# A change to a kernel

A Trainium2 kernel in raw Bass. Each change is traced through the code before it is run; then its result is given, and at the end why.

## The inputs

From the reference program:

~~~python
D_MODEL = 1024
BATCH = 1
SEQ = 1024
DEPTH = 2
DEC_BATCH = 8
DEC_SEQ = 8
PAST_LEN = 1024
PAGE_SIZE = 128
N_A_LAYERS = DEPTH // 2
N_B_LAYERS = DEPTH - N_A_LAYERS
N_HEADS = 16
HEAD_DIM = D_MODEL // N_HEADS
CONV_WIDTH = 3
D_FF = -(-8 * D_MODEL // (3 * 256)) * 256
PLE_DIM = 256
Q_BLOCK = 128
EPS = 1e-6
FORGET_BIAS_INIT = 3.0
kernel_name = "yoco_shortconv_forgetting_attn_step"
_drawn_inputs = setup_inputs
def setup_inputs(seed: int = 0) -> dict:
    key = jax.random.key(seed)
    ks = jax.random.split(key, 28)
    n_pages = PAST_LEN // PAGE_SIZE
    n_used = DEC_BATCH * n_pages
    n_pool = n_used + n_used // 4
    def nrm(k, shape, scale):
        return jax.random.normal(k, shape, jnp.float32) * scale
    return {
        'x_prompt': nrm(ks[0], (BATCH, SEQ, D_MODEL), 1.0),
        'x_sample': nrm(ks[1], (DEC_BATCH, DEC_SEQ, D_MODEL), 1.0),
        'state_conv': nrm(ks[2], (N_A_LAYERS, DEC_BATCH, CONV_WIDTH - 1, D_MODEL), 1.0),
        'cache_k': nrm(ks[3], (n_pool, PAGE_SIZE, N_HEADS, HEAD_DIM), 1.0),
        'cache_v': nrm(ks[4], (n_pool, PAGE_SIZE, N_HEADS, HEAD_DIM), 1.0),
        'cache_logf': jax.nn.log_sigmoid(FORGET_BIAS_INIT + nrm(ks[5], (n_pool, PAGE_SIZE, N_HEADS), 1.0)),
        'page_table': jax.random.permutation(ks[6], n_pool)[:n_used].reshape(DEC_BATCH, n_pages).astype(jnp.int32),
        'p_prompt': nrm(ks[7], (DEPTH, BATCH, SEQ, PLE_DIM), 1.0),
        'p_sample': nrm(ks[8], (DEPTH, DEC_BATCH, DEC_SEQ, PLE_DIM), 1.0),
        'norm_g': 1.0 + nrm(ks[9], (DEPTH, 4, D_MODEL), 0.02),
        'w_in': nrm(ks[10], (N_A_LAYERS, D_MODEL, 3 * D_MODEL), D_MODEL ** -0.5),
        'w_conv': nrm(ks[11], (N_A_LAYERS, CONV_WIDTH, D_MODEL), CONV_WIDTH ** -0.5),
        'w_out': nrm(ks[12], (N_A_LAYERS, D_MODEL, D_MODEL), D_MODEL ** -0.5),
        'g_kv': 1.0 + nrm(ks[13], (D_MODEL,), 0.02),
        'w_k': nrm(ks[14], (D_MODEL, D_MODEL), D_MODEL ** -0.5),
        'w_v': nrm(ks[15], (D_MODEL, D_MODEL), D_MODEL ** -0.5),
        'w_f': nrm(ks[16], (D_MODEL, N_HEADS), D_MODEL ** -0.5),
        'b_f': FORGET_BIAS_INIT + nrm(ks[17], (N_HEADS,), 0.1),
        'w_q': nrm(ks[18], (N_B_LAYERS, D_MODEL, D_MODEL), D_MODEL ** -0.5),
        'w_o': nrm(ks[19], (N_B_LAYERS, D_MODEL, D_MODEL), D_MODEL ** -0.5),
        'w_gate': nrm(ks[20], (DEPTH, D_MODEL, D_FF), D_MODEL ** -0.5),
        'w_up': nrm(ks[21], (DEPTH, D_MODEL, D_FF), D_MODEL ** -0.5),
        'w_down': nrm(ks[22], (DEPTH, D_FF, D_MODEL), D_FF ** -0.5),
        'w_ple': nrm(ks[23], (DEPTH, PLE_DIM, D_MODEL), PLE_DIM ** -0.5),
        'w_ple_gate': nrm(ks[24], (DEPTH, D_MODEL, D_MODEL), D_MODEL ** -0.5),
    }
def setup_inputs(seed=0):
    import zlib
    import numpy as np
    out = dict(_drawn_inputs(seed))
    spreads = {}
    factors = {'g_kv': 2.74}
    for name, (base, spread) in spreads.items():
        noise = np.random.default_rng([zlib.crc32(name.encode()), seed]).standard_normal(out[name].shape)
        drawn = base * np.exp(spread * noise) if base else spread * noise
        out[name] = __import__('jax').numpy.asarray(drawn.astype(out[name].dtype))
    for name, factor in factors.items():
        out[name] = (out[name] * factor).astype(out[name].dtype)
    return out
~~~

## The kernel

This version passes the check below. Parts that the changes do not touch are left out, as marked.

~~~python
from contextlib import ExitStack
import concourse.bass as bass
from concourse import mybir
F32 = mybir.dt.float32
F32R = mybir.dt.float32r
I32 = mybir.dt.int32
ALU = mybir.AluOpType
ACT = mybir.ActivationFunctionType
AX_X = mybir.AxisListType.X
ds = bass.ds
P = 128
D = 1024
C = D // P
SEQ = 1024
NB, NQ = 8, 8
NS = NB * NQ
T = SEQ + NS
H, DH = 16, 64
# ... lines 19 to 24 left out
TILES = [(0, 384), (384, 384), (768, T - 768)]
NT = len(TILES)
TOKB = [(128 * i, 128) for i in range(8)] + [(SEQ, NS)]
NTB = len(TOKB)
# ... lines 29 to 31 left out
SLAB0, BLK0 = {}, {}
_s = _b = 0
for _name, _ns, _nb in STAGES:
    SLAB0[_name], BLK0[_name] = _s, _b
    _s, _b = _s + _ns, _b + _nb
SLABS, BLKS = _s, _b
# ... lines 38 to 50 stand in the diff
REG = C * T * 4
B0 = 16640
A_H, A_XH, A_XL, A_Y, A_G = (B0 + i * REG for i in range(5))
# ... lines 54 to 58 left out
def trunk(nc, ins, outs):
# ... lines 60 to 66 left out
    def sb(name, shape, dt, off):
        return nc.alloc_sbuf_tensor_at(name, shape, dt, offset=off)
    h = sb("h", [P, C, T], F32, A_H)
    xs_hi = sb("xs_hi", [P, C, T], F32R, A_XH)
    xs_lo = sb("xs_lo", [P, C, T], F32R, A_XL)
# ... lines 72 to 80 left out
    zconv = sb("zconv", [P, C, T], F32, A_G)
    mix_lo = sb("mix_lo", [P, C, T], F32R, A_G)
    NPAD = SEQ + 2
    cup = sb("cup", [P, NPAD + NB * (NQ + 2)], F32, A_STG)
    cup_s = cup[:, NPAD:].rearrange("p (b t) -> p b t", b=NB)
# ... lines 86 to 93 stand in the diff
    psq = [sb(f"psq{i}", [P, T], F32, A_XL + 4352 * i) for i in range(2)]
    psq_kv = [sb(f"psq_kv{i}", [P, T], F32, A_Y + 4352 * (1 + i)) for i in range(2)]
    psq_att = [sb(f"psq_att{i}", [P, T], F32, A_G + 4352 * i) for i in range(2)]
# ... lines 97 to 110 left out
    def misc(name, shape, dt=F32):
        nonlocal off
        n = 4
        for s in shape[1:]:
            n *= s
        t = sb(name, shape, dt, off)
        off += (n + 31) // 32 * 32
        assert off <= 229344
        return t
    vecT = misc("vecT", [P, C, NVEC])
    ident = misc("ident", [P, P])
    ones = misc("ones", [P, 1])
# ... lines 123 to 129 stand in the diff
    ident_r = sb("ident_r", [P, P], F32R, off + 1024)
    wf_raw = misc("wf_raw", [P, C, H])
    wf_hi = misc("wf_hi", [P, C, H], F32R)
# ... lines 133 to 179 left out
    SSUM = {"n_ffn0": ssum, "n_kv": ssum_kv, "n_ffn1": ssum}
    PSQ = {"n_ffn0": psq, "n_kv": psq_kv, "n_ffn1": psq}
    with ExitStack() as ctx:
        psum = ctx.enter_context(nc.psum_tensor("psum", [P, 8, 512], F32))
        def sem(name):
            return ctx.enter_context(nc.semaphore(name))
        def acc(b, t):
            return psum[:, 3 * (b % 2) + t, 0:TILES[t][1]]
        raw_landed = [sem(f"raw_landed{i}") for i in range(RAWS)]
        hi_ready = sem("hi_ready")
        lo_ready = sem("lo_ready")
        slab_used = sem("slab_used")
        acc_ready = sem("acc_ready")
        acc_free = sem("acc_free")
        consts = sem("consts")
        vec_landed = sem("vec_landed")
        x_landed = [sem(f"x_landed{i}") for i in range(NTB)]
        vec_tr, vec_done = sem("vec_tr"), sem("vec_done")
        tr_ready = sem("tr_ready")
        tr_act, tr_dve = sem("tr_act"), sem("tr_dve")
# ... lines 200 to 206 stand in the diff
        y_normed, h_added = sem("y_normed"), sem("h_added")
        xs_hi_ready, xs_ready = sem("xs_hi_ready"), sem("xs_ready")
# ... lines 209 to 262 left out
        TR_X, TR_K, TR_V = 0, NTB, 2 * NTB
# ... lines 264 to 290 left out
        def ready(blk, t, two=False, second=0):
# ... lines 292 to 294 left out
                return 13, 7, 6
            return b * 21 + 10, b * 11 + 5, b * 10 + 5
# ... lines 297 to 303 stand in the diff
            return y_prompt[0, b0 * P:b1 * P, m * P:(m + 1) * P].rearrange("(b p) d -> p b d", p=P)
        def y_sample_of(m):
# ... lines 306 to 325 left out
        def _(sp):
# ... lines 327 to 350 left out
                def gate_up(g, n, i=None):
                    for u in range(4):
                        src = (wg, wu)[u % 2]
                        load(n + u, cols(src, g * (2 * P) + (u // 2) * P), C, P, i, 12)
                def down(g, n, i=None):
                    rows = wd[ds(g * (2 * P), 2 * P), :].rearrange("(k p) n -> p k n", p=P)
                    for u in range(2):
                        load(n + u, rows[:, :, u * 512:(u + 1) * 512], 2, 512, i, 12)
# ... lines 359 to 590 left out
        def _(act_e):
            A = nc.scalar.activation
            def hi(n, gain=None, i=None, per=0, multiplied=None):
                out, src = w_hi[n % HLS], raw[n % RAWS]
                if i is None:
                    act_e.wait_ge(raw_landed[n % RAWS], n // RAWS * 16 + 16)
                    if multiplied is None:
                        act_e.wait_ge(slab_used, n + 1)
                    else:
                        act_e.wait_ge(acc_ready, multiplied)
                else:
                    act_e.wait_ge(raw_landed[n % RAWS], i * (per // RAWS * 16) + (n // RAWS * 16 + 16))
                    act_e.wait_ge(slab_used, i * per + (n + 1))
                if gain is None:
                    A(out[:, :], src[:, :], ACT.Copy).then_inc(hi_ready, 1)
                else:
                    for c in range(C):
                        ins = A(out[:, c * P:(c + 1) * P], src[:, c * P:(c + 1) * P], ACT.Copy,
                                scale=vecT[:, c, gain:gain + 1])
                    ins.then_inc(hi_ready, 1)
            def hi_run(n, count, gain=None):
                for j in range(n, n + count):
                    hi(j, gain)
            def block_squares(name, src, m, done, count):
                act_e.wait_ge(done, count)
                if m >= 3:
# ... lines 617 to 649 stand in the diff
                    t0, n = TILES[t]
                    act_e.wait_ge(acc_ready, ready(b0 + m, t) if m < 6 else ready(b0 + 6, t, True, m - 6))
                    if m >= 3:
                        act_e.wait_ge(tile_summed, 21 * b + NT * (m - 3) + t + 1)
                    dst = ssum if m == 0 else squares[m % 2]
                    A(dst[:, t0:t0 + n], acc(b0 + m, t), ACT.Square).then_inc(tile_squared, 1)
                    A(y_[:, m, t0:t0 + n], acc(b0 + m, t), ACT.Copy, scale=vecT[:, m, post_row:post_row + 1])\
                        .then_inc(acc_free, 1)
                def high(t, half):
                    t0, n = TILES[t]
                    act_e.wait_ge(h_dve, 6 * b + 2 * t + half + 1)
                    for c in range(4 * half, 4 * half + 4):
                        ins = A(xs_hi[:, c, t0:t0 + n], h[:, c, t0:t0 + n], ACT.Copy,
                                scale=vecT[:, c, pre_row:pre_row + 1])
                    ins.then_inc((xs_half, xs_hi_ready)[half], 1)
                def h_squares(t, half):
# ... lines 666 to 668 left out
                    A(hsq[half][:, :, 0:n], h[:, 4 * half:4 * half + 4, t0:t0 + n], ACT.Square).then_inc(hsq_ready, 1)
# ... lines 670 to 716 left out
            def deviation(q):
                act_e.wait_ge(tok_sum, q + 1)
                c = tok_col(q)
                A(tok_dev[:, c:c + NT], psum[:, 6, c:c + NT], ACT.Sqrt, bias=eps_c[:, :], scale=1.0 / D)\
                    .then_inc(tok_std, 1)
            def keep_row(q):
# ... lines 723 to 734 stand in the diff
                act_e.wait_ge(tr_ready, 2 * g + 1)
                if tr0 == TR_V and tb < 8:
                    A(v_keys[:, tb, 0:512], psum[:, bank, :], ACT.Copy).then_inc(tr_act, 1)
                    return
# ... lines 739 to 758 stand in the diff
                    .then_inc(conv_rows_done, 1)
            act_e.wait_ge(conv_stored, 32)
            joint("out", y_mix, psq, ROW_G + 1, ROW_G + 2, SLAB0["ffn0"])
            def ffn(layer):
                name = f"ffn{layer}"
                n0, b0 = SLAB0[name], BLK0[name]
                def gate_up(n, blk, chunk, par, i=None, first=False):
                    for j in range(2):
# ... lines 767 to 769 left out
                        for t, (t0, nn) in enumerate(TILES):
# ... lines 771 to 774 left out
                            else:
                                act_e.wait_ge(acc_free, blk * NT + (ACCS + 2 * j * NT + t + 1))
                            A(sig[par][:, j, t0:t0 + nn], act[:, t0:t0 + nn], ACT.Sigmoid).then_inc(sig_ready, 1)
# ... lines 778 to 783 left out
                def down(n, i=None):
                    hi(n + 1, None, i, 12)
                    hi(n + 2, None, i, 12)
# ... lines 787 to 841 left out
            def ple(layer, last_row):
# ... lines 843 to 895 left out
                for m in range(C):
# ... lines 897 to 912 left out
                    if layer == 0 and 0 < m < C - 1:
                        block_squares("n_kv", h, m - 1, ple_added, NT * m)
                if layer == 0:
                    split_hi(NT - 1)
# ... lines 917 to 923 stand in the diff
            ins.then_inc(wf_hi_s, 1)
            hi_run(SLAB0["k"] + 3, 5, ROW_KV)
            hi_run(SLAB0["q"], 1, ROW_G + 4)
# ... lines 927 to 929 left out
            A(flog[:, :], flog[:, :], ACT.Exp, scale=-1.0).then_inc(f_act, 1)
            act_e.wait_ge(f_act, 2)
            A(flog[:, :], flog[:, :], ACT.Ln, bias=ones[0:H, :]).then_inc(f_act, 1)
# ... lines 933 to 939 left out
            A(fsum_hi[:, :], fsum[:, :], ACT.Copy).then_inc(f_act, 1)
            hi_run(SLAB0["v"] + 4, 4, ROW_KV)
            act_e.wait_ge(acc_free, ACCS + NT * (BLK0["v"] + 8))
# ... lines 943 to 1040 left out
        def _(dve):
            V = nc.vector
            def copy(out, in_):
                return V.tensor_scalar(out, in_, 1.0, None, ALU.mult)
            def lo(n, gain=None, i=None, per=0):
                part_hi, part = w_hi[n % HLS], raw[n % RAWS]
                out = w_lo[n % RAWS]
                dve.wait_ge(hi_ready, n + 1 if i is None else i * per + (n + 1))
                if gain is None:
                    V.tensor_tensor(out[:, :], part[:, :], part_hi[:, :].bitcast(F32), ALU.subtract).then_inc(lo_ready, 1)
                else:
                    for c in range(C):
                        k = slice(c * P, (c + 1) * P)
                        ins = V.scalar_tensor_tensor(out[:, k], part[:, k], vecT[:, c, gain:gain + 1],
                                                     part_hi[:, k].bitcast(F32), ALU.mult, ALU.subtract)
                    ins.then_inc(lo_ready, 1)
            def lo_run(n, count, gain=None):
                for j in range(n, n + count):
                    lo(j, gain)
            def tile_ready(blk, t, last=False, two=False, second=0):
# ... lines 1061 to 1088 stand in the diff
                if m >= 2:
                    dve.wait_ge(psq_added, summed + m - 1)
                V.tensor_tensor(SSUM[name][:, :], SSUM[name][:, :], PSQ[name][m % 2][:, :], ALU.add)\
                    .then_inc(psq_added, 1)
# ... lines 1093 to 1103 stand in the diff
                dve.wait_ge(tr_ready, 2 * g + 2)
                if tr0 == TR_V and tb < 8:
                    V.tensor_copy(v_keys[:, tb, 512:D], psum[:, bank, :]).then_inc(tr_dve, 1)
                    return
# ... lines 1108 to 1118 stand in the diff
                    m = i * 2 + u
                    mm = ds(m, 1)
                    base = i * (2 * CONV_STEPS) + u * CONV_STEPS + 1
                    done = [0]
                    def step(ins):
                        ins.then_inc(conv_step, 1)
                        done[0] += 1
                    def after(k):
                        dve.wait_ge(conv_step, base + k)
                    def f(t):
# ... lines 1129 to 1141 stand in the diff
                        ins = V.tensor_tensor(cup[:, 2 + t0:2 + t0 + np_], f(zconv[:, mm, t0:t0 + np_]),
                                              acc(3 * u + 2, t)[:, 0:np_], ALU.mult)
                        if np_ < n:
                            step(ins)
                            ins = V.tensor_tensor(cup_s[:, :, 2:], f(zconv[:, mm, SEQ:T]).rearrange("p (b t) -> p b t", b=NB),
                                                  acc(3 * u + 2, t)[:, np_:n].rearrange("p (b t) -> p b t", b=NB), ALU.mult)
# ... lines 1148 to 1154 stand in the diff
                                       cup_s[:, :, NQ:NQ + 2]))
                    zp = f(zconv[:, mm, 0:SEQ])
                    zs = f(zconv[:, mm, SEQ:T]).rearrange("p (b t) -> p b t", b=NB)
                    for k in range(3):
                        wk = vecT[:, mm, ROW_CONV + k:ROW_CONV + k + 1].rearrange("p a b -> p (a b)")
                        if k == 0:
# ... lines 1161 to 1173 stand in the diff
                    dve.wait_ge(z_hi, i * 2 + (u + 1))
                    V.tensor_tensor(f(mix_lo[:, mm, :]), f(zconv[:, mm, :]), f(mix_hi[:, mm, :]).bitcast(F32), ALU.subtract)\
# ... lines 1176 to 1207 left out
            def joint(name, y_, squares, pre_row, xs0):
# ... lines 1209 to 1216 left out
                def scaled(t, half):
# ... lines 1218 to 1220 left out
                    dve.wait_ge(acc_free, ACCS + ready(b0 + 6, t, True, 1))
                    rb = psum[:, 7, 0:n].rearrange("p (o n) -> p o n", o=1).broadcast_to([P, 4, n])
                    V.tensor_tensor(y_[:, k, t0:t0 + n], y_[:, k, t0:t0 + n], rb, ALU.mult).then_inc(y_scaled, 1)
# ... lines 1224 to 1228 left out
                def low(t, chunks=range(C)):
# ... lines 1230 to 1232 left out
                    if chunks[-1] == C - 1:
                        dve.wait_ge(xs_hi_ready, xs0 + t + 1)
                    for c in chunks:
                        ins = V.scalar_tensor_tensor(xs_lo[:, c, t0:t0 + n], h[:, c, t0:t0 + n],
                                                     vecT[:, c, pre_row:pre_row + 1],
                                                     xs_hi[:, c, t0:t0 + n].bitcast(F32), ALU.mult, ALU.subtract)
# ... lines 1239 to 1245 stand in the diff
                            sum_tile(m, t)
                def h_sums(t):
                    n, done = TILES[t][1], 15 * b + 5 * t
                    for half in range(2):
# ... lines 1250 to 1252 left out
                        dve.wait_ge(hsq_summed, done + 2 * half + 1)
# ... lines 1254 to 1257 left out
                        dve.wait_ge(hsq_summed, done + 4)
# ... lines 1259 to 1357 left out
                def down(slab, blk, i=None):
                    for s in range(2):
                        lo(slab + s + 1, None, i, 12)
                        if s == 0:
                            dve.wait_ge(acc_free, blk * NT + ACCS)
                        for m in range(4):
                            for t in range(NT):
                                down_added(blk, 4 * s + m, t)
# ... lines 1366 to 1411 left out
            def ple(layer):
# ... lines 1413 to 1462 left out
                for m in range(C):
                    if m and n0 + m + 1 < SLABS:
                        lo_run(n0 + m + 1, 1, ROW_KV if n0 + m + 1 == SLAB0["k"] else None)
                    for t, (t0, n) in enumerate(TILES):
# ... lines 1467 to 1469 left out
                        dve.wait_ge(acc_free, ACCS + g + 1)
# ... lines 1471 to 1486 left out
            ple(0)
            def kv_scale(t):
# ... lines 1489 to 1498 stand in the diff
                    return
                dve.wait_ge(wf_hi_s, 1)
# ... lines 1501 to 1505 left out
            for t, (t0, n) in enumerate(TILES):
                dve.wait_ge(f_acc, t + 1)
                V.tensor_tensor(fz[:, t0:t0 + n], psum[0:H, 6 + t % 2, 0:n], rbB[0:H, t0:t0 + n], ALU.mult).then_inc(f_z, 1)
# ... lines 1509 to 1676 left out
        def _(pe):
# ... lines 1678 to 1682 left out
            def slab(n, i=None, per=0):
                pe.wait_ge(lo_ready, n + 1 if i is None else i * per + (n + 1))
            def weights(n, k):
                return w_hi[n % HLS][:, k], w_lo[n % RAWS][:, k]
# ... lines 1687 to 1700 left out
            def block8(blk, par, sl, xh, xl, xs0=None, after_tile=None, behind_pair=None):
                for t, (t0, n) in enumerate(TILES):
                    if behind_pair is None:
                        pe.wait_ge(acc_free, blk * NT + (t + 1))
                    else:
                        pe.wait_ge(acc_free, (blk - behind_pair) * NT + (2 * t + behind_pair + 1))
                    if xs0 is not None:
                        tile_in_parts([(acc(par, t), sl)], xh, xl, xs0, t)
                    else:
                        for c in range(C):
                            wh, wl = weights(sl, slice(c * P, (c + 1) * P))
                            ins = three(acc(par, t), wh, wl, xh[:, c, t0:t0 + n], xl[:, c, t0:t0 + n],
                                        c == 0, c == C - 1)
                        ins.then_inc(acc_ready, 1)
                    if after_tile:
                        after_tile(par, t)
            def transposes_in(tr0, src_of):
                for tb, (t0, n) in enumerate(TOKB):
                    g = tr0 + tb
                    if g >= 3:
                        pe.wait_ge(tr_act, g - 2)
                        pe.wait_ge(tr_dve, g - 2)
                    for half in range(2):
# ... lines 1724 to 1767 stand in the diff
            def plain(name, xh, xl, xs0=None, after=None, start=0, stop=C, after_tile=None):
                for m in range(start, stop):
# ... lines 1770 to 1775 left out
            for t, (t0, n) in enumerate(TILES):
                pe.wait_ge(acc_free, BLK0["out"] * NT + (t + 1))
                for c in range(C - 1):
                    wh, wl = weights(SLAB0["out"], slice(c * P, (c + 1) * P))
# ... lines 1780 to 1782 left out
            for t, (t0, n) in enumerate(TILES):
                wh, wl = weights(SLAB0["out"], slice((C - 1) * P, C * P))
                three(acc(0, t), wh, wl, mix_hi[:, C - 1, t0:t0 + n], mix_lo[:, C - 1, t0:t0 + n],
                      False, True).then_inc(acc_ready, 1)
# ... lines 1787 to 1834 left out
            def first_pair(layer):
# ... lines 1836 to 1850 left out
                for t in range(NT):
# ... lines 1852 to 1866 left out
                    if t < 2:
                        pe.wait_ge(xs_ready, xs0 + t + 1)
# ... lines 1869 to 1876 left out
            def ffn(layer):
                name = f"ffn{layer}"
                n0, b0, c0 = SLAB0[name], BLK0[name], layer * 22
                def pre_rows(u, t):
                    if u == 2:
# ... lines 1882 to 1892 stand in the diff
                    pe.wait_ge(p_landed, 16 * NTB * (layer + 1))
# ... lines 1894 to 1899 left out
                    for tb in range(2 * k, min(2 * k + 2, NTB)):
                        n = TOKB[tb][1]
                        for c in range(2):
                            c0_ = 2 * P * c + P * (tb % 2)
# ... lines 1904 to 1913 stand in the diff
                                for c in range(2):
                                    wh, wl = weights(n + s, slice(c * 512 + m * P, c * 512 + (m + 1) * P))
                                    ins = three(acc(m, t), wh, wl, hid_hi[par][:, c, t0:t0 + nn], hid_lo[par][:, c, t0:t0 + nn],
                                                c == 0, c == 1)
# ... lines 1918 to 1930 stand in the diff
                def embedded(m, t):
                    (t0, n), g = TILES[t], emb_item(layer, m, t)
                    pe.wait_ge(acc_free, g + 1)
                    for c in range(2):
                        wh, wl = weights(n0 - 2 + m // 4, slice(c * 512 + (m % 4) * P, c * 512 + (m % 4 + 1) * P))
                        ins = three(item_bank(g, t), wh, wl, pT_hi[:, c, t0:t0 + n], pT_lo[:, c, t0:t0 + n], c == 0, c == 1)
                    ins.then_inc(acc_ready, 1)
# ... lines 1938 to 1960 left out
                for m in range(1, C):
                    slab(n0 + m)
                    for t, (t0, n) in enumerate(TILES):
                        g = gate_item(layer, m, t)
                        pe.wait_ge(acc_free, g + 1)
                        for c in range(C):
                            wh, wl = weights(n0 + m, slice(c * P, (c + 1) * P))
# ... lines 1968 to 1988 left out
            ffn(0)
# ... lines 1990 to 2001 stand in the diff
                for c in range(C):
# ... lines 2003 to 2010 left out
            def key_row(tb):
# ... lines 2012 to 2019 left out
                pe.wait_ge(tr_act, g)
# ... lines 2021 to 2246 left out
    arrays, ins, outs = {}, [], []
# ... lines 2248 to 2256 left out
~~~

## The check

Each version is built for the chip and then run in the instruction-level simulator with its race detector on. The run must end, and the outputs must be finite and agree with the reference within bounds. A version can fail by a data race, a semaphore race, a deadlock, NaN or inf, wrong values, a read of memory that it has not written, or a refusal by the build. The simulator fills memory that was never written with NaN and refuses most reads of bytes that still belong to an earlier tile.

## Change 1, to the kernel above

~~~diff
--- before.py
+++ after.py
@@ -38,13 +38,9 @@
 RAWS = 3
 HLS = 2
 ACCS = 2 * NT
-PRE = [("pre", 0), ("pre", 1), ("pre", 2)]
-POST = [("post", 0), ("post", 1), ("post", 2)]
-STEP0 = {"n_in": 0, "n_kv": 3}
 TOKS = 3 * NT
 PGRPS = (NTB + 1) // 2
 XS0 = {"in": 0, "ffn0": 3, "pg0": 6, "kvq": 9, "o": 12, "ffn1": 15, "pg1": 18}
-SQ0 = {"n_in": 0}
 PSQ0 = {"n_ffn0": (0, 0), "n_kv": (7, 5), "n_ffn1": (15, 12)}
 JOINT = {"out": 0, "o": 1}
 ROW_G, ROW_KV, ROW_CONV, ROW_STATE, NVEC = 0, 8, 9, 12, 28
@@ -86,8 +82,7 @@
     x_nat = sb("x_nat", [P, 8, D], F32, A_Y)
     xs_nat = sb("xs_nat", [NS, D], F32, A_STG)
     vec_nat = sb("vec_nat", [NVEC, D], F32, A_STG + 4096)
-    xn = [sb(f"xn{i}", [P, C, 384], F32, A_G + 12288 * i) for i in range(2)]
-    sqp = [sb(f"sqp{i}", [P, 2, 384], F32, A_G + 24576 + 3072 * i) for i in range(2)]
+    x_square = [sb(f"x_square{i}", [P, D], F32, A_G + 4096 * i) for i in range(2)]
     rbB = sb("rbB", [P, T], F32, A_RB)
     ssum = sb("ssum", [P, T], F32, A_STG)
     ssum_kv = sb("ssum_kv", [P, T], F32, A_Y)
@@ -123,7 +118,10 @@
     eps_c = misc("eps_c", [P, 1])
     tok_dev = misc("tok_dev", [P, TOKS * NT])
     tok_inv = misc("tok_inv", [P, TOKS * NT])
-    warm = misc("warm", [P, 4])
+    warm = misc("warm", [P, 5])
+    x_sum = misc("x_sum", [P, NTB])
+    x_dev = misc("x_dev", [P, NTB])
+    x_inv = misc("x_inv", [P, NTB])
     convT = misc("convT", [P, C, 2 + 2 * NB])
     causal = sb("causal", [P, P], F32, off)
     causal_r = sb("causal_r", [P, P], F32R, off + 512)
@@ -200,7 +198,8 @@
         rows_stored = [sem(f"rows_stored{i}") for i in range(2)]
         psq_ready, psq_added = sem("psq_ready"), sem("psq_added")
         post_sum = sem("post_sum")
-        sq_ready, sq_used = sem("sq_ready"), sem("sq_used")
+        x_zero, x_squared = sem("x_zero"), sem("x_squared")
+        x_std, x_ready, x_row, x_kept = sem("x_std"), sem("x_ready"), sem("x_row"), sem("x_kept")
         std_ready, rb_ready, rb_used = sem("std_ready"), sem("rb_ready"), sem("rb_used")
         y_gained = sem("y_gained")
         last_squared, last_summed = sem("last_squared"), sem("last_summed")
@@ -297,7 +296,8 @@
         def st_mid(b, first):
             n, na, nv = st_before(b)
             return (n + 8, na + 4, nv + 4) if first else (n + 11, na + 6, nv + 5)
-        CONV_STEPS = 14
+        CONV_STEPS = 15
+        X_BANK = (0, 2, 4, 6, 1, 4, 6, 1, 4)
         def y_block(tb):
             return min(tb * P, T - P)
         def y_rows_of(m, b0, b1):
@@ -617,33 +617,13 @@
                     act_e.wait_ge(psq_added, PSQ0[name][1] + m - 2)
                 dst = SSUM[name] if m == 0 else PSQ[name][m % 2]
                 A(dst[:, :], src[:, m, :], ACT.Square).then_inc(psq_ready, 1)
-            def norm(name, seq, between=None):
-                s0, pending = STEP0[name], None
-                for k, (kind, t) in enumerate(seq):
-                    s = s0 + k
-                    t0, n = TILES[t]
-                    if between and k == NT - 1:
+            def key_norm(between):
+                for t, (t0, n) in enumerate(TILES):
+                    if t == NT - 1:
                         between()
-                    if kind == "post":
-                        act_e.wait_ge(post_sum, t + 1)
-                    else:
-                        for j in range(4):
-                            q = SQ0[name] + 4 * t + j
-                            act_e.wait_ge(sq_used, q + 1)
-                            A(sqp[q % 2][:, :, 0:n], h[:, 2 * j:2 * j + 2, t0:t0 + n], ACT.Square)\
-                                .then_inc(sq_ready, 1)
-                        act_e.wait_ge(sq_used, 2 + SQ0[name] + 4 * t + 4)
-                    A(psum[:, 6 + s % 2, 0:n], psum[:, 6 + s % 2, 0:n], ACT.Sqrt, bias=eps_c[:, :], scale=1.0 / D)\
+                    act_e.wait_ge(post_sum, t + 1)
+                    A(psum[:, 6 + t % 2, 0:n], psum[:, 6 + t % 2, 0:n], ACT.Sqrt, bias=eps_c[:, :], scale=1.0 / D)\
                         .then_inc(std_ready, 1)
-                    if pending is not None:
-                        pending()
-                        pending = None
-                    if kind == "pre":
-                        def pending(s=s, t=t, t0=t0, n=n):
-                            act_e.wait_ge(rb_used, s + 1)
-                            A(xs_hi[:, :, t0:t0 + n], xn[t % 2][:, :, 0:n], ACT.Copy).then_inc(xs_hi_ready, 1)
-                if pending is not None:
-                    pending()
             def joint(name, y_, squares, post_row, pre_row, ffn_slab):
                 b, n0, b0 = JOINT[name], SLAB0[name], BLK0[name]
                 def take(m, t):
@@ -723,12 +703,34 @@
                 t0, n = TILES[q % NT]
                 act_e.wait_ge(row_ready, q + 1)
                 A(rbB[:, t0:t0 + n], psum[:, 7, 0:n], ACT.Copy).then_inc(row_kept, 1)
-            def take_in():
-                for tb, (t0, n) in enumerate(TOKB):
-                    act_e.wait_ge(tr_ready, 2 * (TR_X + tb) + 1)
-                    bank = 2 * (tb % 3)
-                    A(h[:, 0:4, t0:t0 + n], psum[:, bank, :].rearrange("p (c t) -> p c t", c=4)[:, :, 0:n], ACT.Copy)\
-                        .then_inc(tr_act, 1)
+            def take_in(tb):
+                t0, n = TOKB[tb]
+                act_e.wait_ge(tr_ready, 2 * (TR_X + tb) + 1)
+                A(h[:, 0:4, t0:t0 + n], psum[:, X_BANK[tb], :].rearrange("p (c t) -> p c t", c=4)[:, :, 0:n], ACT.Copy)\
+                    .then_inc(tr_act, 1)
+            def x_high(t):
+                t0, n = TILES[t]
+                act_e.wait_ge(tr_act, 3 * t + 3)
+                act_e.wait_ge(tr_dve, 3 * t + 3)
+                for c in range(C):
+                    ins = A(xs_hi[:, c, t0:t0 + n], h[:, c, t0:t0 + n], ACT.Copy, scale=vecT[:, c, ROW_G:ROW_G + 1])
+                ins.then_inc(xs_hi_ready, 1)
+            def x_squares(t):
+                for tb in range(3 * t, 3 * t + 3):
+                    n = TOKB[tb][1]
+                    src = x_nat[:, tb, :] if tb < 8 else xs_nat[:, :]
+                    if tb > 1:
+                        act_e.wait_ge(x_squared, tb - 1)
+                    A(x_square[tb % 2][0:n, :], src, ACT.Square, accum_out=x_sum[0:n, tb:tb + 1]).then_inc(x_squared, 1)
+                act_e.wait_ge(x_squared, 3 * t + 3)
+                if t == NT - 1:
+                    act_e.wait_ge(x_zero, 1)
+                A(x_dev[:, 3 * t:3 * t + 3], x_sum[:, 3 * t:3 * t + 3], ACT.Sqrt, bias=eps_c[:, :], scale=1.0 / D)\
+                    .then_inc(x_std, 1)
+            def x_row_kept(t):
+                t0, n = TILES[t]
+                act_e.wait_ge(x_row, t + 1)
+                A(rbB[:, t0:t0 + n], psum[:, 6 + t % 2, 0:n], ACT.Copy).then_inc(x_kept, 1)
             def row(tr0, tb, bank=None):
                 g, r, n = tr0 + tb, ROWS0[tr0] + tb, TOKB[tb][1]
                 bank = 2 * (g % 3) if bank is None else bank
@@ -739,20 +741,33 @@
                 if r >= 2:
                     act_e.wait_ge(rows_stored[r % 2], 16 * (r // 2))
                 A(rows_out[r % 2][0:n, 0:512], psum[0:n, bank, :], ACT.Copy).then_inc(tr_act, 1)
-            take_in()
+            act_e.wait_ge(consts, 3)
+            A(warm[:, 4:5], eps_c[:, :], ACT.Sqrt)
+            for tb in range(3):
+                take_in(tb)
+                if tb < 2:
+                    hi(tb)
             act_e.wait_ge(vec_tr, 1)
             A(vecT[:, :, :].rearrange("p c n -> p (c n)"), psum[:, 6, 0:C * NVEC], ACT.Copy).then_inc(vec_done, 1)
-            act_e.wait_ge(tr_dve, NTB)
-            hi_run(0, 1)
-            norm("n_in", PRE)
+            act_e.wait_ge(vec_done, 1)
+            x_high(0)
+            for tb in range(3, 7):
+                take_in(tb)
+            x_high(1)
+            take_in(7)
+            take_in(8)
+            x_high(2)
+            for t in range(NT):
+                x_squares(t)
+            for t in range(NT):
+                x_row_kept(t)
             with act_e.Fori(0, C // 2) as i:
                 for u in range(2):
                     for j in range(3):
-                        hi(3 * u + j + 1, None, i, 6)
+                        hi(3 * u + j + 2, None, i, 6)
                     act_e.wait_ge(conv_step, i * (2 * CONV_STEPS) + (u + 1) * CONV_STEPS)
                     m = i * 2 + u
                     A(mix_hi[:, ds(m, 1), :], zconv[:, ds(m, 1), :], ACT.Copy).then_inc(z_hi, 1)
-            hi_run(SLAB0["out"] + 1, 1)
             for j in range(2):
                 act_e.wait_ge(conv_tr, j + 1)
                 A(conv_rows[:, 512 * j:512 * j + 512], psum[0:2 + 2 * NB, 6 + j, :], ACT.Copy)\
@@ -917,7 +932,7 @@
                     block_squares("n_kv", h, C - 1, ple_added, NT * C)
             ple(0, ffn(0))
             hi_run(SLAB0["k"] + 1, 1, ROW_KV)
-            norm("n_kv", POST, between=lambda: hi(SLAB0["k"] + 2, ROW_KV))
+            key_norm(lambda: hi(SLAB0["k"] + 2, ROW_KV))
             act_e.wait_ge(wf_landed, 32)
             for c in range(C):
                 ins = A(wf_hi[:, c, :], wf_raw[:, c, :], ACT.Copy, scale=vecT[:, c, ROW_KV:ROW_KV + 1])
@@ -1061,28 +1076,6 @@
                 dve.wait_ge(acc_ready, ready(blk, t, two, second))
                 if last:
                     dve.sem_inc(slab_used, 1)
-            def norm(name, seq, pre_row, xs0):
-                s0, pending = STEP0[name], None
-                for k, (kind, t) in enumerate(seq):
-                    s = s0 + k
-                    t0, n = TILES[t]
-                    rb = psum[:, 6 + s % 2, 0:n]
-                    dve.wait_ge(std_ready, s + 1)
-                    V.reciprocal(rb, rb).then_inc(rb_ready, 1)
-                    if t == 2:
-                        dve.wait_ge(xs_ready, xs0 + 1)
-                    dve.wait_ge(rb_ready, s + 1)
-                    for c in range(C):
-                        ins = V.scalar_tensor_tensor(xn[t % 2][:, c, 0:n], h[:, c, t0:t0 + n],
-                                                     vecT[:, c, pre_row:pre_row + 1], rb, ALU.mult, ALU.mult)
-                    ins.then_inc(rb_used, 1)
-                    if pending is not None:
-                        pending()
-                    def pending(t=t, t0=t0, n=n):
-                        dve.wait_ge(xs_hi_ready, xs0 + t + 1)
-                        V.tensor_tensor(xs_lo[:, :, t0:t0 + n], xn[t % 2][:, :, 0:n], xs_hi[:, :, t0:t0 + n].bitcast(F32),
-                                        ALU.subtract).then_inc(xs_ready, 1)
-                pending()
             def add_squares(name, m):
                 squared, summed = PSQ0[name]
                 dve.wait_ge(psq_ready, squared + m + 1)
@@ -1093,11 +1086,22 @@
             dve.sem_inc(acc_free, ACCS)
             dve.sem_inc(slab_used, HLS)
             dve.sem_inc(hid_ready, NT)
-            for tb, (t0, n) in enumerate(TOKB):
+            def take_in(tb):
+                t0, n = TOKB[tb]
                 dve.wait_ge(tr_ready, 2 * (TR_X + tb) + 2)
-                bank = 2 * (tb % 3) + 1
-                V.tensor_copy(h[:, 4:8, t0:t0 + n], psum[:, bank, :].rearrange("p (c t) -> p c t", c=4)[:, :, 0:n])\
+                V.tensor_copy(h[:, 4:8, t0:t0 + n], psum[:, X_BANK[tb] + 1, :].rearrange("p (c t) -> p c t", c=4)[:, :, 0:n])\
                     .then_inc(tr_dve, 1)
+            def x_low(t):
+                t0, n = TILES[t]
+                dve.wait_ge(tr_dve, 3 * t + 3)
+                dve.wait_ge(xs_hi_ready, XS0["in"] + t + 1)
+                for c in range(C):
+                    ins = V.scalar_tensor_tensor(xs_lo[:, c, t0:t0 + n], h[:, c, t0:t0 + n], vecT[:, c, ROW_G:ROW_G + 1],
+                                                 xs_hi[:, c, t0:t0 + n].bitcast(F32), ALU.mult, ALU.subtract)
+                ins.then_inc(xs_ready, 1)
+            def x_inverse(t):
+                dve.wait_ge(x_std, t + 1)
+                V.reciprocal(x_inv[:, 3 * t:3 * t + 3], x_dev[:, 3 * t:3 * t + 3]).then_inc(x_ready, 1)
             def row(tr0, tb, bank=None):
                 g, r, n = tr0 + tb, ROWS0[tr0] + tb, TOKB[tb][1]
                 bank = 2 * (g % 3) + 1 if bank is None else bank
@@ -1108,11 +1112,20 @@
                 if r >= 2:
                     dve.wait_ge(rows_stored[r % 2], 16 * (r // 2))
                 V.tensor_copy(rows_out[r % 2][0:n, 512:D], psum[0:n, bank, :]).then_inc(tr_dve, 1)
-            dve.wait_ge(vec_done, 1)
-            lo_run(0, 1)
-            dve.wait_ge(tr_act, NTB)
-            dve.wait_ge(tr_dve, NTB)
-            norm("n_in", PRE, ROW_G + 0, XS0["in"])
+            V.memset(x_sum[:, :], 0.0).then_inc(x_zero, 1)
+            for tb in range(6):
+                take_in(tb)
+                if tb < 2:
+                    lo(tb)
+            x_low(0)
+            for tb in range(6, NTB):
+                take_in(tb)
+            x_low(1)
+            x_low(2)
+            for t in range(NT):
+                x_inverse(t)
+            dve.wait_ge(acc_ready, 2 * NT)
+            dve.wait_ge(x_kept, NT)
             V.memset(cup[:, 0:2], 0.0).then_inc(conv_step, 1)
             with dve.Fori(0, C // 2) as i:
                 for u in range(2):
@@ -1129,13 +1142,15 @@
                         return t.rearrange("p o t -> p (o t)")
                     blk = i * 6 + 3 * u
                     for part, dst in enumerate((bgate, zconv)):
-                        lo(3 * u + part + 1, None, i, 6)
                         for t, (t0, n) in enumerate(TILES):
                             tile_ready(blk + part, t, t == NT - 1)
-                            copy(f(dst[:, mm, t0:t0 + n]), acc(3 * u + part, t)).then_inc(acc_free, 1)
-                    lo(3 * u + 3, None, i, 6)
+                            V.tensor_tensor(f(dst[:, mm, t0:t0 + n]), acc(3 * u + part, t), rbB[:, t0:t0 + n], ALU.mult)\
+                                .then_inc(acc_free, 1)
+                        lo(3 * u + part + 2, None, i, 6)
                     dve.wait_ge(conv_step, base)
                     dve.wait_ge(acc_free, blk * NT + (ACCS + 2 * NT))
+                    step(V.tensor_tensor(f(zconv[:, mm, :]), f(zconv[:, mm, :]), rbB[:, :], ALU.mult))
+                    after(1)
                     for t, (t0, n) in enumerate(TILES):
                         tile_ready(blk + 2, t, t == NT - 1)
                         np_ = min(t0 + n, SEQ) - t0
@@ -1148,7 +1163,7 @@
                         ins.then_inc(acc_free, 1)
                     step(copy(cup_s[:, :, 0:2], f(vecT[:, mm, ROW_STATE:ROW_STATE + 2 * NB])
                                        .rearrange("p (b t) -> p b t", b=NB)))
-                    after(2)
+                    after(3)
                     dve.wait_ge(acc_free, blk * NT + (ACCS + 3 * NT))
                     step(copy(f(convT[:, mm, 0:2]), cup[:, SEQ:SEQ + 2]))
                     step(copy(f(convT[:, mm, 2:]).rearrange("p (b t) -> p b t", b=NB),
@@ -1161,13 +1176,14 @@
                             step(V.tensor_scalar(zp, cup[:, 0:SEQ], wk, None, ALU.mult))
                             step(V.tensor_scalar(zs, cup_s[:, :, 0:NQ], wk, None, ALU.mult))
                         else:
-                            after(4 + 2 * k)
+                            after(5 + 2 * k)
                             step(V.scalar_tensor_tensor(zp, cup[:, k:k + SEQ], wk, zp, ALU.mult, ALU.add))
                             step(V.scalar_tensor_tensor(zs, cup_s[:, :, k:k + NQ], wk, zs, ALU.mult, ALU.add))
-                    after(10)
+                    lo(3 * u + 4, None, i, 6)
+                    after(11)
                     step(V.tensor_tensor(f(zconv[:, mm, 0:544]), f(zconv[:, mm, 0:544]), f(bgate[:, mm, 0:544]), ALU.mult))
                     step(V.tensor_tensor(f(zconv[:, mm, 544:T]), f(zconv[:, mm, 544:T]), f(bgate[:, mm, 544:T]), ALU.mult))
-                    assert done[0] == 12
+                    assert done[0] == 13
                     dve.sem_inc(conv_step, 1)
                     after(CONV_STEPS - 1)
                     dve.sem_inc(conv_step, 1)
@@ -1239,7 +1255,8 @@
                     if chunks[-1] == C - 1:
                         ins.then_inc(xs_ready, 1)
                 for m in range(6):
-                    lo(n0 + m + 1)
+                    if name == "o" or m:
+                        lo(n0 + m + 1)
                     for t in range(NT):
                         tile_ready(b0 + m, t, t == NT - 1)
                         if m:
@@ -1489,10 +1506,9 @@
                 t0, n = TILES[t]
                 if t == 0:
                     tile_ready(BLK0["k"], 2, True)
-                k = STEP0["n_kv"] + t
-                dve.wait_ge(std_ready, k + 1)
-                V.reciprocal(rbB[:, t0:t0 + n], psum[:, 6 + k % 2, 0:n]).then_inc(rb_ready, 1)
-                dve.wait_ge(rb_ready, k + 1)
+                dve.wait_ge(std_ready, t + 1)
+                V.reciprocal(rbB[:, t0:t0 + n], psum[:, 6 + t % 2, 0:n]).then_inc(rb_ready, 1)
+                dve.wait_ge(rb_ready, t + 1)
                 dve.sem_inc(rb_used, 1)
             def forget_weights(m):
                 if m != 1:
@@ -1724,44 +1740,84 @@
                         for c in range(4):
                             ins = src_of(tb, t0, n, half, c, 2 * (g % 3) + half)
                         ins.then_inc(tr_ready, 1)
-            def norm(name, seq, take=None):
-                all_ones = ones[:, 0:1].broadcast_to([P, P])
-                for k, (kind, t) in enumerate(seq):
-                    if take is not None and k not in take:
-                        continue
-                    s = STEP0[name] + k
-                    t0, n = TILES[t]
-                    if s >= 2:
-                        pe.wait_ge(rb_used, s - 1)
-                    out = psum[:, 6 + s % 2, 0:n]
-                    if kind == "post":
-                        pe.wait_ge(psq_added, PSQ0[name][1] + C - 1)
-                        M(out, all_ones, SSUM[name][:, t0:t0 + n], start=True, stop=True).then_inc(post_sum, 1)
-                        continue
-                    for j in range(4):
-                        q = SQ0[name] + 4 * t + j
-                        pe.wait_ge(sq_ready, q + 1)
-                        M(out, all_ones, sqp[q % 2][:, 0, 0:n], start=j == 0, stop=False)
-                        M(out, all_ones, sqp[q % 2][:, 1, 0:n], start=False, stop=j == 3).then_inc(sq_used, 1)
-            pe.sem_inc(sq_used, 2)
+            def key_sums(t):
+                t0, n = TILES[t]
+                if t >= 2:
+                    pe.wait_ge(rb_used, t - 1)
+                pe.wait_ge(psq_added, PSQ0["n_kv"][1] + C - 1)
+                M(psum[:, 6 + t % 2, 0:n], ones[:, 0:1].broadcast_to([P, P]), ssum_kv[:, t0:t0 + n], start=True,
+                  stop=True).then_inc(post_sum, 1)
+            def x_in(tb):
+                n = TOKB[tb][1]
+                src = x_nat[:, tb, :] if tb < 8 else xs_nat[:, :]
+                pe.wait_ge(x_landed[tb], 16)
+                if tb == 3:
+                    pe.wait_ge(vec_done, 1)
+                elif tb > 3:
+                    pe.wait_ge(tr_act, tb - 2)
+                    pe.wait_ge(tr_dve, tb - 2)
+                for half in range(2):
+                    for c in range(4):
+                        f0 = (4 * half + c) * P
+                        ins = nc.tensor.transpose(psum[:, X_BANK[tb] + half, c * P:c * P + n], src[:, f0:f0 + P],
+                                                  ident[0:n, 0:n])
+                    ins.then_inc(tr_ready, 1)
+            def x_inverse_row(t):
+                pe.wait_ge(x_ready, t + 1)
+                if t == 0:
+                    pe.wait_ge(tr_act, NTB)
+                    pe.wait_ge(tr_dve, NTB)
+                elif t == 2:
+                    pe.wait_ge(x_kept, 1)
+                for j in range(3):
+                    n = TOKB[3 * t + j][1]
+                    ins = M(psum[:, 6 + t % 2, j * P:j * P + n], x_inv[0:n, 3 * t + j:3 * t + j + 1].broadcast_to([n, P]),
+                            ident[0:n, 0:n], start=True, stop=True)
+                ins.then_inc(x_row, 1)
+            def start_high(u, t):
+                t0, n = TILES[t]
+                pe.wait_ge(acc_free, u * NT + t + 1)
+                if t:
+                    pe.wait_ge(tr_act, NTB)
+                    pe.wait_ge(tr_dve, NTB)
+                for c in range(C):
+                    wh, wl = weights(u, slice(c * P, (c + 1) * P))
+                    M(acc(u, t), wh, xs_hi[:, c, t0:t0 + n], start=c == 0, stop=False)
+                    M(acc(u, t), wl, xs_hi[:, c, t0:t0 + n], start=False, stop=False)
+            def start_low(u, t):
+                t0, n = TILES[t]
+                for c in range(C):
+                    wh, _ = weights(u, slice(c * P, (c + 1) * P))
+                    ins = M(acc(u, t), wh, xs_lo[:, c, t0:t0 + n], start=False, stop=c == C - 1)
+                ins.then_inc(acc_ready, 1)
             pe.wait_ge(consts, 4)
-            def x_in(tb, t0, n, half, c, bank):
-                src = x_nat[:, tb, :] if tb < 8 else xs_nat[:, :]
-                if half == 0 and c == 0:
-                    pe.wait_ge(x_landed[tb], 16)
-                f0 = (4 * half + c) * P
-                return nc.tensor.transpose(psum[:, bank, c * P:c * P + n], src[:, f0:f0 + P], ident[0:n, 0:n])
-            transposes_in(TR_X, x_in)
+            for tb in range(3):
+                x_in(tb)
             pe.wait_ge(vec_landed, 64)
             for c in range(C):
                 ins = nc.tensor.transpose(psum[:, 6, c * NVEC:(c + 1) * NVEC], vec_nat[:, c * P:(c + 1) * P],
                                           ident[0:NVEC, 0:NVEC])
             ins.then_inc(vec_tr, 1)
-            pe.wait_ge(vec_done, 1)
-            pe.wait_ge(tr_act, NTB)
-            pe.wait_ge(tr_dve, NTB)
-            norm("n_in", PRE)
-            with pe.Fori(0, C // 2) as i:
+            for tb in range(3, 6):
+                x_in(tb)
+            slab(0)
+            for t in range(NT):
+                pe.wait_ge(xs_hi_ready, XS0["in"] + t + 1)
+                start_high(0, t)
+                if t == 0:
+                    for tb in range(6, NTB):
+                        x_in(tb)
+                    slab(1)
+                start_high(1, t)
+                pe.wait_ge(xs_ready, XS0["in"] + t + 1)
+                start_low(0, t)
+                start_low(1, t)
+            for t in range(NT):
+                x_inverse_row(t)
+            for u in range(2, 6):
+                slab(u)
+                block8(u, u, u, xs_hi, xs_lo, XS0["in"])
+            with pe.Fori(1, C // 2) as i:
                 for u in range(6):
                     slab(u, i, 6)
                     block8(i * 6 + u, u, u, xs_hi, xs_lo, XS0["in"])
@@ -1882,11 +1938,11 @@
                         token_rows(TOKS * layer + NT + t)
                         if t < NT - 1:
                             pre_sums(layer, t + 1)
-                def gate_up(n, blk, i=None, first=False):
+                def gate_up(n, blk, first=False):
                     if first:
                         first_pair(layer)
                     for u in range(2 if first else 0, 4):
-                        slab(n + u, i, 12)
+                        slab(n + u)
                         block8(blk + u, u, n + u, xs_hi, xs_lo, None, pre_rows if first else None,
                                u - 2 if first else None)
                 def p_turned(k):
@@ -1904,10 +1960,10 @@
                             ins = nc.tensor.transpose(psum[:, 6 + k % 2, c0_:c0_ + n], p_nat[0:n, tb, c * P:(c + 1) * P],
                                                       ident[0:n, 0:n])
                     ins.then_inc(p_tr, 1)
-                def down(n, blk, chunks, par, i=None, last=False):
+                def down(n, blk, chunks, par, last=False):
                     pe.wait_ge(hid_ready, chunks * NT + NT)
                     for s in range(2):
-                        slab(n + s, i, 12)
+                        slab(n + s)
                         for m in range(4):
                             for t, (t0, nn) in enumerate(TILES):
                                 pe.wait_ge(acc_free, blk * NT + ((4 * s + m) * NT + t + 1))
@@ -1918,13 +1974,11 @@
                                 ins.then_inc(acc_ready, 1)
                             if last and 4 * s + m < PGRPS:
                                 p_turned(4 * s + m)
-                gate_up(n0, b0, None, True)
-                with pe.Fori(0, 5) as i:
-                    gate_up(n0 + 4, i * 24 + (b0 + 4), i)
-                    down(n0 + 8, i * 24 + (b0 + 8), i * 4 + (c0 + 2), 0, i)
-                    gate_up(n0 + 10, i * 24 + (b0 + 16), i)
-                    down(n0 + 14, i * 24 + (b0 + 20), i * 4 + (c0 + 4), 1, i)
-                down(n0 + 64, b0 + 124, c0 + 22, 0, None, True)
+                gate_up(n0, b0, True)
+                for g in range(10):
+                    gate_up(n0 + 6 * g + 4, b0 + 12 * g + 4)
+                    down(n0 + 6 * g + 8, b0 + 12 * g + 8, c0 + 2 * g + 2, g % 2)
+                down(n0 + 64, b0 + 124, c0 + 22, 0, True)
             def ple(layer):
                 n0, b0 = SLAB0[f"pg{layer}"], BLK0[f"pg{layer}"]
                 q = TOKS * layer + 2 * NT
@@ -1990,12 +2044,13 @@
             ple(0)
             def kv_squares(m, t):
                 if m == 1 and t == 0:
-                    norm("n_kv", POST, (0, 1))
+                    key_sums(0)
+                    key_sums(1)
                 elif m == 1 and t == 1:
-                    norm("n_kv", POST, (2,))
+                    key_sums(2)
             plain("k", xs_hi, xs_lo, XS0["kvq"], after_tile=kv_squares)
             pe.wait_ge(wf_lo_s, 1)
-            pe.wait_ge(rb_used, STEP0["n_kv"] + NT)
+            pe.wait_ge(rb_used, NT)
             for t, (t0, n) in enumerate(TILES):
                 if t == 2:
                     pe.wait_ge(f_z, 1)
~~~

### Trace

1. Hunks in order.
   - Constants: `PRE`, `POST`, `STEP0`, `SQ0` go.
   - Buffers: `xn`, `sqp` become two `x_square` at A_G. `warm` grows to 5 columns; `x_sum`, `x_dev`, `x_inv` are added.
   - Semaphores: `sq_*` go, `x_zero` to `x_kept` come.
   - `CONV_STEPS` is 15, and `X_BANK` is new.
   - ScalarE: `key_norm`, `take_in(tb)`, `x_high`, `x_squares`, `x_row_kept`; the `hi` indices in the loop rise by one.
   - VectorE: `take_in`, `x_low`, `x_inverse`; `rbB` is multiplied in the conv loop; `lo` calls move.
   - TensorE: `x_in`, `x_inverse_row`, `start_high`/`start_low`; the first conv trip is peeled and the ffn loop unrolled.
   - Key sums use banks 6 + t%2.

2. Space. `warm` is 20 bytes, still padded to 32. Three [P, 9] tiles take 64 bytes each, so growth is 192 bytes. The total hides in unprinted lines; `assert off <= 229344` guards it.

3. PSUM in the intake. X_BANK gives tb0 0/1, tb1 2/3, tb2 4/5, tb3 6/7, tb4 1/2, tb5 4/5, tb6 6/7, tb7 1/2, tb8 4/5. The vector transpose sits in bank 6. tb3 waits `vec_done` 1. tb4 waits both counts at 2: bank 1 was read by VectorE (tb0), bank 2 by ScalarE (tb1), both inside 2. tb5 waits 3 (tb2), tb6 waits 4 (tb3), tb7 waits 5 (tb4), tb8 waits 6 (tb5). Each previous owner is drained.

4. Do the open accumulations collide with this? `acc(0,0)` is bank 0 and `acc(1,0)` bank 3. `start_high(0, 0)` follows `xs_hi_ready` 1, which ScalarE gives after `tr_act` 3 and `tr_dve` 3, so tb0 and tb1 are drained. tb6 to tb8 touch only 6/7, 1/2, 4/5. For t = 1 and 2 the banks are 1, 4 and 2, 5, and `if t:` waits both counts at 9. `first_mm` clears bits only in its own bank, per the Trainium skill's PSUM page, so banks 0 and 3 keep their partial sums until `start_low` ends them.

5. Deadlock in the intake. ScalarE: take 0, hi 0, take 1, hi 1, take 2, vecT, `x_high(0)`, take 3 to 6, `x_high(1)`, take 7 and 8. VectorE: take 0, lo 0, take 1, lo 1, take 2 to 5, `x_low(0)`, take 6 to 8. `x_high(0)` needs `tr_dve` 3, reached. VectorE's take 5 needs TensorE's tb5, which needs `tr_act` 3, reached before `x_high(0)`. TensorE's tb6 needs `tr_act` 4, given after `x_high(0)`, which needs nothing later. `x_high(1)` comes after take 6, which TensorE supplies behind `start_high(0, 0)`. `start_low` needs `xs_ready` 1, which needs only take 5 and `x_high(0)`. No cycle.

6. Counting accumulators. Order is block 0 t, block 1 t, so `acc_ready` 1 to 6 is interleaved. Could VectorE read block 0 tile 1 at value 2, when only block 1 tile 0 was done? `dve.wait_ge(acc_ready, 2 * NT)` demands 6 first. `acc_free` starts at 6, enough for u*3 + t + 1.

7. Token sums. The memset of `x_sum` covers all columns, yet `x_zero` is awaited only after the squares of the last tile. Could it erase or race with ScalarE's `accum_out`? `x_squares(0)` follows `x_high(2)`, which waits `tr_dve` 9; those increments come from VectorE instructions queued after the memset. ScalarE/VectorE queues are strict FIFO, and the kernel already covers eight chunk writes by the increment on the last. The memset is therefore complete. Rows 64 to 127 of column 8 are 0, giving sqrt(eps), finite and never used because `x_inv[0:n, ...]` has n = 64. Buffer reuse: square tb waits `x_squared` tb-1, the writer tb-2.

8. Row broadcast. The stationary operand is [n, P] of inverses, the moving one ident [n, n], so output [p, j] is the inverse of token j. Widths for t = 2 are 128, 128, 64: 320, matching the tile. Bank 6 and 7 wait `tr_act`/`tr_dve` 9, and t = 2 waits `x_kept` 1 for bank 6. Each `start=True` group is a single matmul, so cleared bits do no harm.

9. Aliases. `x_square` and `zconv` share A_G; `cup` and `xs_nat` share A_STG. The first VectorE writes to them come after `dve.wait_ge(x_kept, NT)`, which follows all squares on ScalarE. What else shares A_RB while `rbB` now lives through the conv loop is left out. `bgate`'s address is also unprinted, but its first write follows the same wait.

10. Mathematics. `xs` is x times gain. `bgate` gets rbB once. `zconv` gets it once at evacuation and again in the added step, so the product with the unscaled third projection carries both factors. The added step follows `acc_free` at blk*3 + 12, and `after(1)` closes its read.

11. Conv steps. Scale 1; sample product 2; state copy 3, then `after(3)`; convT 4, 5; k=0 gives 6, 7; k=1 waits 7; gives 8, 9; k=2 waits 9; gives 10, 11; `after(11)`; final 12, 13. With two sem_incs the total is 15. ScalarE waits i*30 + (u+1)*15 = base + 14, all thirteen steps plus one inc.

12. Slabs. Up front 0, 1. The loop has hi 3u+2, 3, 4, the same for lo: 2 to 7, plus 6i. The last trip makes 25, which is out+1 (24+1); the removed `hi_run` and the skipped `lo` at m = 0 for "out" match. hi(2) needs `slab_used` 3, given by block 0's last tile. hi(25) needs 26 = 2 + 24, given after slab 23, before VectorE's `lo(3 * u + 4)`. Overwriting `w_lo[n % 3]` follows the use of slab n-3. The loader's own waits are left out; slab 25 is now wanted before the last conv ends.

13. Peeled trip. u = 0, 1 started early, 2 to 5 by block8, then Fori(1, 4): slabs 6 to 23. Complete.

14. ffn unroll. With g = 2i: slab 12i+4, block 24i+4, chunks 4i+2, par 0. With g = 2i+1: slab 12i+10, block 24i+16, down 14 and 20, chunks 4i+4, par 1. Identical to the old loop; the last `down` passes `True` in the fifth place, `last`.

15. Keys. `std_ready`, `rb_ready`, `rb_used` now start at 0, and all printed waits drop by 3. Bank 6 is reused at t = 2 after `rb_used` 1. Key sums wait the last `psq_added`, behind every ple addition. The forget product waits `rb_used` 3.

16. `act_e.wait_ge(consts, 3)` before reading `eps_c`: which constant raises the third count is left out. The result lands only in `warm`. `vecT` in `x_low` is ordered through `xs_hi_ready`, which ScalarE raises after `vec_done`.

17. No printed line yields a fault. The riskiest new accesses are the early accumulation in banks 0 and 3 beside transposes, closed by `X_BANK` and the wait for `xs_hi_ready` 1, and the `x_sum` memset, closed by `tr_dve` 9. Remaining doubt lies in the unprinted `consts` order, the A_RB neighbours and the loader. The forecast is a pass.

Verdict before the run: it passes the check (chance of passing: 83 in 100).

### Result

The version passed the check. It also gave the right result on a Trainium2 chip.

## Why change 1 passed

A near version failed with a data race:

~~~text
RaceCondition: Single-core race (core 0)
READ(w_hi0_59) without proper synchronization with prior op WRITE(w_hi0_59) which is Activation instruction #82, but this READ is only synchronized with Activation instructions through #81.
Prior Instruction I-2631 : ACT Activation wait:S[slab_used]>=R[Activation_tmp_2628] out=[dt.float32r@w_hi0_59_set:[[1024, 128], [1, 1024]]] in=[dt.float32@raw0_56_set:[[1024, 128], [1, 1024]], 0, 1, 0] func=ActivationFunctionType.Copy  update:S[hi_ready]++1
[cut]
~~~

From that version to this one:

~~~diff
--- before.py
+++ after.py
@@ -1822,8 +1822,4 @@
                     slab(u, i, 6)
                     block8(i * 6 + u, u, u, xs_hi, xs_lo, XS0["in"])
-            with pe.Fori(0, C // 2) as i:
-                for u in range(6):
-                    slab(u, i, 6)
-                    block8(i * 6 + u, u, u, xs_hi, xs_lo, XS0["in"])
             def plain(name, xh, xl, xs0=None, after=None, start=0, stop=C, after_tile=None):
                 for m in range(start, stop):
~~~

The riskiest place is the split TensorE stream. Two slabs start early, four follow in `for u in range(2, 6):`, and `with pe.Fori(1, C // 2) as i:` covers 6 to 23. Each input slab is multiplied exactly once, and `slab` waits for `lo_ready` at n + 1. VectorE raises that only after waiting for `hi_ready` at n + 1, so the wait also orders TensorE's read of `w_hi` behind ScalarE's write. This rule comes from the code.

The near version kept a second loop, `pe.Fori(0, C // 2)`. It asks for `lo_ready` 1 to 24 again, which the first 24 slabs have already met, so those waits hold nothing back while ScalarE goes on refilling the two `w_hi` buffers. The message names a write to `w_hi0_59` from `raw0_56` with a register wait on `slab_used`. In the printed conv loop such a write is slab 6, 12, 18 or 24; likely it is 24, since TensorE had been ordered only up to slab 23. The printed part of the message names the buffer but not the reading instruction; likely it is the repeated loop's slab 0. Removing that loop leaves no stale wait.

The early accumulations are kept apart from the transposes by `X_BANK`, by the wait of `xs_hi_ready` for tile 0, and by the waits of `tr_act` and `tr_dve` for `NTB` for tiles 1 and 2.

The trace in hindsight. The forecast was right. Step 13 decided it by counting slabs 2 to 5 and then 6 to 23, though it did not quote the `lo_ready` wait that makes a second pass unsafe. Step 11 is false in "sample product 2": `step(ins)` there counts the prompt product of tile 2, and the sample product raises `acc_free`. Its totals stand: 13 steps, 15 increments. Steps 2, 9, 12 and 16 left open the space total, A_RB's neighbours, the loader and the `consts` order; the pass shows no fault there in the simulated run, and the chip run gave the right result.

To carry over. When the first trip of a loop is peeled, count that the peeled part and the remaining loop together issue each slab once on the consuming engine, because a repeated wait on a growing semaphore is already met and no longer orders the read behind the refill.
